# A change to a kernel

A Trainium2 kernel in Tile. Each change is traced through the code before it is run; then its result is given, and at the end why.

## The inputs

From the reference program:

~~~python
D_MODEL = 1024
BATCH = 1
SEQ = 512
DEPTH = 2
CHUNK = 64
N_MIXERS = 2
N_SB_LAYERS = (DEPTH + 1) // 2
N_TM_LAYERS = DEPTH // 2
SB_HEADS = 16
SB_HEAD_DIM = D_MODEL // SB_HEADS
SB_QBLOCK = 128
TM_CHUNK = 128
TM_GROUPS = 8
TM_GROUP_DIM = D_MODEL // TM_GROUPS
D_FF = -(-8 * D_MODEL // (3 * 256)) * 256
EPS = 1e-6
kernel_name = "hybrid_stickbreak_tokenmlp_swiglu"
_drawn_inputs = setup_inputs
def setup_inputs(seed: int = 0) -> dict:
    key = jax.random.key(seed)
    ks = jax.random.split(key, 24)
    D = D_MODEL
    def nrm(k, shape, s):
        return jax.random.normal(k, shape, jnp.float32) * s
    return {
        "x": nrm(ks[0], (BATCH, SEQ, D), 1.0),
        "c": nrm(ks[1], (BATCH, D), 1.0),
        "mix_ada_w": nrm(ks[2], (DEPTH, D, 3 * D), 0.5 * D ** -0.5),
        "mix_ada_b": nrm(ks[3], (DEPTH, 3 * D), 0.02),
        "mix_pre_g": 1.0 + nrm(ks[4], (DEPTH, D), 0.02),
        "mix_post_g": 1.0 + nrm(ks[5], (DEPTH, D), 0.02),
        "sb_w_qkv": nrm(ks[6], (N_SB_LAYERS, D, 3 * D), D ** -0.5),
        "sb_w_o": nrm(ks[7], (N_SB_LAYERS, D, D), D ** -0.5),
        "tm_w_in": nrm(ks[8], (N_TM_LAYERS, D, 2 * D), D ** -0.5),
        "tm_ln_g": 1.0 + nrm(ks[9], (N_TM_LAYERS, D), 0.02),
        "tm_w_s": nrm(ks[10], (N_TM_LAYERS, TM_GROUPS, TM_CHUNK, TM_CHUNK), TM_CHUNK ** -0.5),
        "tm_b_s": 1.0 + nrm(ks[11], (N_TM_LAYERS, TM_GROUPS, TM_CHUNK), 0.02),
        "tm_w_out": nrm(ks[12], (N_TM_LAYERS, D, D), D ** -0.5),
        "ffn_ada_w": nrm(ks[13], (DEPTH, D, 3 * D), 0.5 * D ** -0.5),
        "ffn_ada_b": nrm(ks[14], (DEPTH, 3 * D), 0.02),
        "ffn_pre_g": 1.0 + nrm(ks[15], (DEPTH, D), 0.02),
        "ffn_post_g": 1.0 + nrm(ks[16], (DEPTH, D), 0.02),
        "ffn_w_gate": nrm(ks[17], (DEPTH, D, D_FF), D ** -0.5),
        "ffn_w_up": nrm(ks[18], (DEPTH, D, D_FF), D ** -0.5),
        "ffn_w_down": nrm(ks[19], (DEPTH, D_FF, D), D_FF ** -0.5),
    }
def setup_inputs(seed=0):
    import zlib
    import numpy as np
    out = dict(_drawn_inputs(seed))
    spreads = {}
    factors = {'mix_pre_g': 5.84,
     'mix_post_g': 6.536,
     'tm_ln_g': 59.49,
     'tm_b_s': 52.241,
     'ffn_pre_g': 5.039,
     'ffn_post_g': 22.288}
    for name, (base, spread) in spreads.items():
        noise = np.random.default_rng([zlib.crc32(name.encode()), seed]).standard_normal(out[name].shape)
        drawn = base * np.exp(spread * noise) if base else spread * noise
        out[name] = __import__('jax').numpy.asarray(drawn.astype(out[name].dtype))
    for name, factor in factors.items():
        out[name] = (out[name] * factor).astype(out[name].dtype)
    return out
~~~

## The kernel

This version passes the check below. Parts that the changes do not touch are left out, as marked.

~~~python
from contextlib import ExitStack
import numpy as np
import concourse.bass as bass
import concourse.tile as tile
from concourse import mybir
from concourse._compat import with_exitstack
F32 = mybir.dt.float32
F32R = mybir.dt.float32r
AF = mybir.ActivationFunctionType
ALU = mybir.AluOpType
P = 128
T = 512
NT = T // P
D = 1024
KD = D // P
DFF = 2816
KF = DFF // P
NPAIR = 8
EPS = 1e-6
@with_exitstack
def trunk(ctx: ExitStack, tc: tile.TileContext, A: dict, out: bass.AP):
    nc = tc.nc
    consts = ctx.enter_context(tc.tile_pool(name="consts", bufs=1))
    wraw = ctx.enter_context(tc.tile_pool(name="wraw", bufs=2))
    wpool = ctx.enter_context(tc.tile_pool(name="wpool", bufs=5))
    adas = ctx.enter_context(tc.tile_pool(name="adas", bufs=1))
    npool = ctx.enter_context(tc.tile_pool(name="npool", bufs=2))
    small = ctx.enter_context(tc.tile_pool(name="small", bufs=4))
    s4 = ctx.enter_context(tc.tile_pool(name="s4", bufs=28))
    dram = ctx.enter_context(tc.tile_pool(name="dram", bufs=1, space=bass.MemoryType.DRAM))
    psum = ctx.enter_context(tc.tile_pool(name="psum", bufs=1, space=bass.MemoryType.PSUM))
    uid = [0]
    last_sqrt = [None]
    last_act = [None]
    def nm(s):
        uid[0] += 1
        return f"{s}_{uid[0]}"
    def slot(dt, name, a=2, b=512):
        return s4.tile([P, a, b], dt, tag="s4", name=nm(name))
    def bank(name, tag="b"):
        return psum.tile([P, 512], F32, tag=tag, bufs=6 if tag == "b" else 2, name=nm(name))
    dve, act = nc.vector, nc.scalar
    pe = {"prev": None, "chain": False}
    def pe_op(b):
        if pe["chain"] and pe["prev"] is not None:
            order(b, pe["prev"])
        pe["prev"] = b
    def order(b, before):
        tc.add_manual_dep(
            b.ins, before.ins.name,
            mybir.DependencyInfo(mybir.DependencyClass.NoSync, mybir.DependencyReason.DATA),
            reason="order",
        )
    def mm(o, l, r, start, stop, after=None):
        b = nc.tensor.matmul(o, l, r, start=start, stop=stop, skip_group_check=True)
        pe_op(b)
        if after is not None:
            order(b, after)
    last_tp = [None]
    def transpose(o, i):
        last_tp[0] = nc.tensor.transpose(o, i, ident)
        pe_op(last_tp[0])
    def mm3(o, lh, ll, rh, rl, start, stop):
        mm(o, lh, rh, start, False)
        mm(o, lh, rl, False, False)
        mm(o, ll, rh, False, stop)
    def load(dst, src):
        nc.sync.dma_start(out=dst, in_=src)
    def split(hi, lo, src, hi_dve=False):
        if hi_dve:
            dve.tensor_copy(hi, src)
        else:
            act.activation(hi, src, AF.Copy)
        dve.tensor_tensor(lo, src, hi.bitcast(F32), ALU.subtract)
    stream = []
    got = []
    turn = [-1]
    wpools = [(wpool, 5)]
    fwork = {}
    raws = []
    def wload():
        src, a, b, key = stream[len(raws)]
        if src is None:
            raws.append(block_loads(key[1]))
            return
        raw = wraw.tile([P, a, b], F32, tag="raw", name=nm("raw"))
        load(raw[:], src)
        raws.append(raw)
    def wemit():
        n = len(got)
        src, a, b, key = stream[n]
        if len(raws) == n:
            wload()
        if src is None:
            if len(raws) == n + 1 < len(stream) and stream[n + 1][0] is None:
                wload()
            got.append(blocks(*raws[n]))
            return
        raw = raws[n]
        h, l = wtile(a, b)
        split(h[:], l[:], raw[:])
        got.append((h, l))
    def wtile(a, b):
        turn[0] = (turn[0] + 1) % sum(c for _, c in wpools)
        pool = wpools[0][0] if turn[0] < wpools[0][1] else wpools[1][0]
        return (
            pool.tile([P, a, b], F32R, tag="wh", name=nm("wh")),
            pool.tile([P, a, b], F32R, tag="wl", name=nm("wl")),
        )
    def block_loads(idx):
        x = wraw.tile([P, KD, P], F32, tag="raw", name=nm("rawx"))
        y = fwork["raw"].tile([P, KD, P], F32, tag="raw2", name=nm("rawy"))
        load(x[:], A["wx"][idx])
        load(y[:], A["wy"][idx])
        return x, y
    def blocks(xr, yr):
        fp = fwork["pool"]
        x = wtile(KD, P)
        split(x[0][:], x[1][:], xr[:])
        b21 = [fp.tile([P, 4, P], F32R, tag=f"b21{i}", name=nm("b21")) for i in range(2)]
        split(b21[0][:], b21[1][:], yr[:, 0:4, :])
        f13 = fp.tile([P, KD, P], F32, tag="f13", name=nm("f13"))
        dve.tensor_tensor(
            f13[:].rearrange("p (a k) f -> p a (k f)", a=2),
            xr[:].rearrange("p (a k) f -> p a (k f)", a=2),
            yr[:, 4:8, :].rearrange("p (a k) f -> p a (k f)", a=1).to_broadcast([P, 2, 512]),
            ALU.add,
        )
        t13 = wtile(KD, P)
        split(t13[0][:], t13[1][:], f13[:])
        f24 = fp.tile([P, KD, P], F32, tag="f24", bufs=1, name=nm("f24"))
        dve.tensor_tensor(f24[:, 0:4, :], f13[:, 0:4, :], xr[:, 4:8, :], ALU.add)
        dve.tensor_tensor(f24[:, 4:8, :], f24[:, 0:4, :], yr[:, 0:4, :], ALU.add)
        t24 = wtile(KD, P)
        split(t24[0][:], t24[1][:], f24[:])
        def half(t, i):
            return lambda k: (t[0][:, 4 * i + k, :], t[1][:, 4 * i + k, :])
        return {
            "B11": half(x, 0), "B22": half(x, 1), "B21": half(b21, 0),
            "T1": half(t13, 0), "T3": half(t13, 1), "T2": half(t24, 0), "T4": half(t24, 1),
        }
    taken = [0]
    def wget(src, look=3):
        n = taken[0]
        taken[0] += 1
        while len(got) < min(n + 1 + look, len(stream)):
            wemit()
        assert stream[n][3] == src, (stream[n][3], src)
        return got[n]
    def wadd(key, a, b, *idx):
        ap = A[key]
        stream.append((ap[idx], a, b, (key,) + idx))
    NH = 3
    NU = 5
# ... lines 155 to 164 left out
    for k in range(KD):
        wadd("wo", 1, D, k)
    for l in range(2):
        for f in range(NH):
            wadd("wgu", 8, P, l, f, 0)
            wadd("wgu", 8, P, l, f, 1)
        for f in range(NH, KF):
            stream.append((None, 0, 0, ("blocks", (l, f - NH))))
        for f in range(KF):
            wadd("wdown", 1, D, l, f)
# ... lines 175 to 184 left out
    st0 = tc.tile_pool(name="st0", bufs=1)
    stp = st0.__enter__()
    def ada0_raw(b, q):
        nk, n = (4, 256) if b < 2 else (2, 512)
        raw = stp.tile([P, nk, n], F32, tag="ra", bufs=8, name=nm("ada0"))
        load(raw[:], A["ada0s"][b, q] if b < 2 else A["ada0p"][b - 2, q])
        return raw
    cT = consts.tile([P, KD], F32, name="cT")
    load(cT[:], A["c"])
    x0, a0 = [], []
    for tt in range(NT):
        xt = slot(F32, "x0", 1, 1024)
        load(xt[:, 0, :], A["x"][tt * P : (tt + 1) * P, :])
        x0.append(xt[:, 0, :])
        if tt == 0:
            identt = consts.tile([P, P], F32, name="identt")
            load(identt[:], A["consts"][:, 0, :])
            cols = consts.tile([P, 4, KD], F32, name="cols")
            load(cols[:], A["cols"])
        elif tt == 3:
            a0.extend(ada0_raw(0, q) for q in range(2))
    wload()
    a1 = [ada0_raw(1, q) for q in range(2)]
    wload()
    ident = identt[:]
    ones_r = consts.tile([P, P], F32R, name="ones")[:]
    epsb = consts.tile([P, 1], F32, name="epsb")
    dve.memset(epsb[:], EPS)
    oneb = consts.tile([P, 1], F32, name="oneb")
    dve.memset(oneb[:], 1.0)
    sc = consts.tile([P, KD], F32, name="sc")
    last_act[0] = act.activation(sc[:], cT[:], AF.Silu)
    with tc.issue_after(last_act[0].ins):
        nc.scalar.preload_act_table_set("sqrt_and_others")
    lng = cols[:, 3, :]
    def ada_stt(acc, w, kk):
        dve.scalar_tensor_tensor(
            acc, w, sc[:, kk : kk + 1], acc, ALU.mult, ALU.add
        )
    ada = {}
    class Bg:
        def __init__(self, *parts, slots=False):
            self.slots = slots
            self.bank = lambda: bank("adaps", "p")
            self.parts = [
                (n, int(s), int(s) + (n != "G"), {"G": 2, "A": 1, "B": 0}[n]) for n, s in parts
            ]
            self.gen = self.run()
        def run(self):
            for name, at, s, part in self.parts:
                acc = slot(F32, name, 1, D)[:, 0, :]
                ada[name, at] = acc
                nc.gpsimd.memset(acc, 0.0)
                load(acc[0:1, :], A["adab"][s, part])
                for k in range(KD):
                    if self.slots:
                        raw = slot(F32, "rawada", 1, D)[:, 0, :]
                    else:
                        raw = fwork["raw"].tile([P, D], F32, tag="raw2", name=nm("rawada"))[:]
                    load(raw, A["ada"][s, part, k])
                    if self.slots:
                        yield
                    ada_stt(acc, raw, k)
                    if not self.slots:
                        yield
            for name, at, s, part in self.parts:
                acc = ada[name, at]
                if part:
                    row = A["pre_g"] if part == 1 else A["post_g"]
                    g = slot(F32, "g", 1, D)[:, 0, :]
                    load(g, row[s : s + 1, :].to_broadcast([P, D]))
                for b in range(2):
                    c = slice(b * 512, (b + 1) * 512)
                    h = adas.tile([P, 512], F32R, tag="acch", name=nm("acch"))
                    l = adas.tile([P, 512], F32R, tag="accl", name=nm("accl"))
                    split(h[:], l[:], acc[:, c])
                    yield
                    yield
                    ps = self.bank()
                    mm(ps[:], ones_r, h[:], True, False, last_tp[0])
                    mm(ps[:], ones_r, l[:], False, True)
                    if part == 0:
                        act.activation(acc[:, c], ps[:], AF.Copy)
                    elif part == 1:
                        dve.scalar_tensor_tensor(acc[:, c], ps[:], 1.0, g[:, c], ALU.add, ALU.mult)
                    else:
                        dve.tensor_tensor(acc[:, c], ps[:], g[:, c], ALU.mult)
        def step(self, n=1):
            while n and next(self.gen, self) is not self:
                n -= 1
            return n
    def rms(part, first=None):
        bias = epsb
        if first is not None:
            bias = small.tile([P, 1], F32, tag="ss", name=nm("ss"))
            dve.tensor_scalar(bias[:], first, 1.0 / D, EPS, ALU.mult, ALU.add)
        sd = small.tile([P, 1], F32, tag="sd", name=nm("sd"))
        last_sqrt[0] = act.activation(sd[:], part, AF.Sqrt, bias=bias[:], scale=1.0 / D)
        r = small.tile([P, 1], F32, tag="r", name=nm("r"))
        return sd, r
    def new_hT():
        return [
            (slot(F32R, "hTh"), slot(F32R, "hTl")) for _ in range(KD // 2)
        ]
    def hTk(hT, k, lo, n):
        h, l = hT[k // 2]
        return h[:, k % 2, lo : lo + n], l[:, k % 2, lo : lo + n]
    def hB(hT, k, lo, n):
        h, l = hT[lo // 256, k // 4]
        lo %= 256
        return h[:, k % 4, lo : lo + n], l[:, k % 4, lo : lo + n]
    def boundary(s, tt, y, xin, hT, S, tag):
        halves = [slice(0, 512), slice(512, D)]
        sq = [small.tile([P, 1], F32, tag=f"sq{hf}", name=nm("sq")) for hf in range(2)]
        t = npool.tile([P, D], F32, tag="n", name=nm("t"))
        for hf, c in enumerate(halves):
            act.activation(junk[:, c], y[hf][:], AF.Square, accum_out=sq[hf][:])
            if hf == 1:
                sd, r2 = rms(sq[1][:], sq[0][:])
            dve.tensor_tensor(t[:, c], y[hf][:], ada["G", s][:, c], ALU.mult)
        dve.reciprocal(r2[:], sd[:])
        x = xin(tt)
        if s == 3:
            for c in halves:
                dve.scalar_tensor_tensor(x[:, c], t[:, c], r2[:, 0:1], x[:, c], ALU.mult, ALU.add)
                load(out[tt * P : (tt + 1) * P, c], x[:, c])
            return
        dve.scalar_tensor_tensor(x[:], t[:], r2[:, 0:1], x[:], ALU.mult, ALU.add)
        xd[tt] = dram.tile([P, D], F32, tag=f"x{tt}", bufs=2, name=nm("xd"))
        nc.gpsimd.dma_start(out=xd[tt][:], in_=x)
        sx = small.tile([P, 1], F32, tag="sx", name=nm("sx"))
        act.activation(junk[:], x[:], AF.Square, accum_out=sx[:])
        sd, r1 = rms(sx[:])
        dve.tensor_tensor(t[:], x[:], ada["A", s], ALU.mult)
        dve.reciprocal(r1[:], sd[:])
        dve.scalar_tensor_tensor(t[:], t[:], r1[:, 0:1], ada["B", s], ALU.mult, ALU.add)
        late = []
        for q in range(2):
            ps = bank("tp", tag)
            for k in range(4):
                kk = q * 4 + k
# ... lines 326 to 338 left out
    def sums(S, tt, a):
# ... lines 340 to 345 left out
        f, g = [npool.tile([P, 2, 4, P], F32, tag="n", name=nm("fs")) for _ in range(2)]
        c0, c1 = [S["c", q][:, :, c] for q in range(2)]
        def part(n, f):
            split(S[n][0][:, :, c], S[n][1][:, :, c], f)
        dve.tensor_tensor(f[:, 0], c0, a[0], ALU.subtract)
# ... lines 351 to 358 left out
    def x_load(tt):
        t = slot(F32, "x", 1, D)[:, 0, :]
        load(t, xd[tt][:] if tt in xd else A["x"][tt * P : (tt + 1) * P, :])
        return t
    def out_proj(s, nk, get_act, wkey, J, bg, hT, nxt=(), pre=None, S=None, steps=0, bg2=None):
        last = 0 if steps else 3
        mid = min(nk - J, -(-8 * len(bg.parts) // steps) + 1) if steps else None
        yp = None
        y = [[None, None] for _ in range(NT)]
        def step(k, tt, a, w, halves=(0, 1)):
            for hf in halves:
                if k == 0 or k == mid and tt == last:
                    y[tt][hf] = bank("y", "p" if tt == last else "b")
                mm3(
                    y[tt][hf][:],
                    a[0][:, tt * P : (tt + 1) * P], a[1][:, tt * P : (tt + 1) * P],
                    w[0][:, 0, hf * 512 : (hf + 1) * 512],
                    w[1][:, 0, hf * 512 : (hf + 1) * 512],
                    k == 0 or k == mid and tt == last, k == nk - 1 or k + 1 == mid and tt == last,
                )
# ... lines 379 to 429 left out
    def sqrt_table():
        with tc.issue_after(last_act[0].ins):
            nc.scalar.preload_act_table_set("sqrt_and_others")
    bg = Bg("G0", "A0", "B0")
    b1 = consts.tile([P, KD], F32, name="b1")
    dve.tensor_scalar(b1[:], cols[:, 0, :], 1.0, None, ALU.add)
    xhT = [slot(F32, "xhT") for _ in range(4)]
    def norm0(tt):
        xt = x0[tt]
        junk = npool.tile([P, D], F32, tag="n", name=nm("junk"))
        sx = small.tile([P, 1], F32, tag="sx", name=nm("sx"))
        act.activation(junk[:], xt, AF.Square, accum_out=sx[:])
        sd, r1 = rms(sx[:])
        dve.reciprocal(r1[:], sd[:])
        dve.tensor_scalar(xt, xt, r1[:, 0:1], None, ALU.mult)
# ... lines 445 to 459 left out
    V = [[slot(F32, "V") for _ in range(2)] for _ in range(2)]
    def v_step(vb, hf, k, w):
        for part in range(2):
            v_part(vb, k, w, part)
    def v_part(vb, k, w, part):
        for tt in range(NT):
            h = hTk(hT, k, tt * P, P)[part]
            for e in range(2 - part):
                mm(
                    vb[tt][:], h, w[e][:, k % 2, :], k == 0 and part + e == 0,
                    k == KD - 1 and part == 1,
                )
    def v_evac(vb, hf):
        for tt in range(NT):
            act.activation(V[hf][tt // 2][:, tt % 2, :], vb[tt][:], AF.Copy)
    onec = oneb[:, 0:1]
    def ada0_sum(raws, n, nk, tag="acch"):
        acc = adas.tile([P, 512], F32, tag=tag, name=nm("acc"))
        nc.gpsimd.memset(acc[:, :n], 0.0)
        for q, raw in enumerate(raws):
            for k in range(nk):
                ada_stt(acc[:, :n], raw[:, k, :], q * nk + k)
        return acc
    def cols0(acc, n):
        ps = bank("ab0", "p")
        for i in range(n):
            mm(ps[:, i : i + 1], acc[:, i * P : (i + 1) * P], onec, True, True)
        return ps
    def h0(ps, i, k):
        Ac = small.tile([P, 1], F32, tag="Ac", name=nm("Ac"))
        Bc = small.tile([P, 1], F32, tag="Bc", name=nm("Bc"))
        dve.tensor_scalar(
            Ac[:], ps[:, i : i + 1], b1[:, k : k + 1], cols[:, 2, k : k + 1], ALU.add, ALU.mult
        )
        dve.tensor_scalar(Bc[:], ps[:, i + 1 : i + 2], cols[:, 1, k : k + 1], None, ALU.add)
        xk = xhT[k // 2][:, k % 2, :]
        h, l = hTk(hT, k, 0, T)
        act.activation(h, xk, AF.Identity, scale=Ac[:], bias=Bc[:])
        act.activation(xk, xk, AF.Identity, scale=Ac[:], bias=Bc[:])
        dve.tensor_tensor(l, xk, h.bitcast(F32), ALU.subtract)
    wv0, wqk0 = [], []
    def qk0_step(k):
        for w, pb in zip(wqk0, (pq0, pk0)):
            h, l = hTk(hT, k, 0, T)
            mm3(pb[:], w[0][:, k, :], w[1][:, k, :], h, l, k == 0, k == KD - 1)
# ... lines 505 to 507 left out
    acc = ada0_sum(a0, 256, 4)
    wv0.append(wget(("wv", 0, 0), 0))
    a2 = [ada0_raw(2, q) for q in range(4)]
    h0(cols0(acc, 2), 0, 0)
    acc = ada0_sum(a1, 256, 4, "accl")
    wqk0.append(wget(("wqk", 0, 0), 0))
    vb = [bank("v0") for _ in range(NT)]
    pq0, pk0 = bank("pq"), bank("pk")
    v_part(vb, 0, wv0[0], 0)
    h0(cols0(acc, 2), 0, 1)
    v_part(vb, 0, wv0[0], 1)
    wqk0.append(wget(("wqk", 0, 1), 0))
    wload()
    acc = ada0_sum(a2, 512, 2)
    for b in range(1, 4):
        if b > 1:
            v_step(vb, 0, 2 * b - 2, wv0[b - 1])
        qk0_step(2 * b - 2)
        an = [ada0_raw(b + 2, q) for q in range(4)] if b < 3 else []
        if b == 1:
            v_step(vb, 0, 1, wv0[0])
        ps = cols0(acc, 4)
        h0(ps, 0, 2 * b)
        wv0.append(wget(("wv", 0, b), 0))
        h0(ps, 2, 2 * b + 1)
        if b < 3:
            wload()
            acc = ada0_sum(an, 512, 2, ("acch", "accl")[b % 2])
        if b > 1:
# ... lines 537 to 539 left out
        v_step(vb, 0, k, wv0[3])
        qk0_step(k)
    cc = stp.tile([P, P], F32, name="cc")
    load(cc[:], A["consts"][:, 2, :])
    act.activation(ones_r, cc[:], AF.Copy)
    st0.__exit__(None, None, None)
    fwork["raw"] = ctx.enter_context(tc.tile_pool(name="wraw2", bufs=2))
    v_evac(vb, 0)
    o8 = []
    with tc.tile_pool(name="att", bufs=1) as att, tc.tile_pool(name="att2", bufs=4) as att2:
        qk = {}
        def evac_q(i, pq):
            q = slot(F32R, "q")
            act.activation(q[:, 0, :], pq[:], AF.Copy, scale=0.125)
            dve.scalar_tensor_tensor(
                q[:, 1, :], pq[:], 0.125, q[:, 0, :].bitcast(F32), ALU.mult, ALU.subtract
            )
            qk[i] = [q]
        def evac_k(i, pk):
            kt = slot(F32R, "k")
            split(kt[:, 0, :], kt[:, 1, :], pk[:])
            qk[i].append(kt)
        early = {"y": {3: [None, None], 2: [None, None]}, "w": []}
        def filler():
            for i in range(1, NPAIR):
                for e, evac in enumerate((evac_q, evac_k)):
                    pb = bank("pqk", "p")
                    w = wget(("wqk", i, e))
                    for k in range(KD):
                        h, l = hTk(hT, k, 0, T)
                        mm3(pb[:], w[0][:, k, :], w[1][:, k, :], h, l, k == 0, k == KD - 1)
                        if k == KD - 1:
                            evac(i, pb)
                        yield
            bg.step(99)
            early["w"].extend(wget(("wo", k)) for k in range(NEARLY))
            for tt, y in early["y"].items():
                tok = slice(tt * P, (tt + 1) * P)
                for k, w in enumerate(early["w"]):
                    for hf in range(2):
                        if k == 0:
                            y[hf] = bank("y", "p" if tt == 3 else "b")
                        c = slice(hf * 512, (hf + 1) * 512)
                        mm3(
                            y[hf][:], o8[k][:, 0, tok], o8[k][:, 1, tok],
                            w[0][:, 0, c], w[1][:, 0, c], k == 0, False,
                        )
                        yield
        NEARLY = 4
        FIRST = (4, 4, 6)
        FILLS = (2, 3, 2, 2, 2, 2, 3)
        LAST = (1, 2, 1, 1, 1, 1, 1), (3, 0, 2, 0, 2, 3, 0)
        fgen = filler()
        def fill(n, at=None):
            for j in range(n):
                next(fgen, None)
                if j == at:
                    bg.step(1)
        tri = att.tile([P, T + 4], F32, name="tri")
        nc.gpsimd.memset(tri[:], 0.0)
        nc.gpsimd.memset(tri[:, :1], 1.0)
        load(tri[:, 1 : P + 1], A["consts"][:, 1, :])
        left = att.tile([P, 2, T + 4], F32, name="left")
        nc.gpsimd.memset(left[:], 1.0)
        def attend(i):
            weights = {}
            vc = slice(i % 4 * P, (i % 4 + 1) * P)
            vhf = i // 4
            def layout(js):
                offs, N = {}, 0
                for j in js:
                    offs[j] = N
                    N += T - P * j
                return offs, N
            def scores(js):
                q, kt = qk[i]
                offs, N = layout(js)
                for j in js:
                    o, n = offs[j], T - P * j
                    js_ = slice(j * P, (j + 1) * P)
                    for t, (a, b) in enumerate(((0, 0), (0, 1), (1, 0))):
                        for h in range(2):
                            r = slice(64 * h, 64 * h + 64)
                            mm(
                                zb[h][:, o : o + n], q[r, a, js_], kt[r, b, j * P : T],
                                j == js[0] and t == 0, t == 2,
                            )
                wide = js[0] != 2
                g = att.tile(
                    [P, 2, T + 4 if wide else 260], F32, tag=f"ga{wide}",
                    bufs=3 if wide else 1, name=nm("ga"),
                )
                with tc.issue_after(table.ins):
                    for h in range(2):
                        last_act[0] = act.activation(g[:, h, :N], zb[h][:, :N], AF.Sigmoid, scale=-1.0)
                for h in range(2):
                    for e, j in enumerate(js):
                        o, n = offs[j], T - P * j
                        dve.tensor_tensor_scan(
                            left[:, h, o + 1 : o + e + 1 + n], g[:, h, o - e : o + n],
                            tri[:, 1 - e : n + 1], 1.0, ALU.mult, ALU.max,
                        )
                M = N + len(js) - 1
                dve.tensor_tensor(g[:, :, :M], left[:, :, :M], left[:, :, 1 : M + 1], ALU.subtract)
                for e, j in enumerate(js):
                    weights[j] = (g, offs[j] + e)
            turned = {}
            def flip(blocks, h):
                ps = tw[h]
                n = 0
                for jj, js in blocks:
                    for j in js:
                        g, o = weights[j]
                        o += (jj - j) * P
                        transpose(ps[:, n : n + P], g[:, h, o : o + P])
                        n += P
                ar = att2.tile([P, T], F32, tag="ar", name=nm("ar"))
                act.activation(ar[:, :n], ps[:, :n], AF.Copy)
                turned[blocks[0][0], h] = ar
            def values(blocks, stop):
                start = blocks is LATE
                n = 0
                for jj, js in blocks:
                    w = len(js) * P
                    for h in range(2):
                        lane = slice(64 * h, 64 * h + 64)
                        mm(
                            avs[i % 2][lane, js[0] * P : js[0] * P + w],
                            V[vhf][jj // 2][:, jj % 2, vc][:, lane],
                            turned[blocks[0][0], h][:, n : n + w],
                            start and n == 0, stop and jj == 3,
                        )
                    n += w
            def finish():
                o = slot(F32R, "o")
                o8.append(o)
                split(o[:, 0, :], o[:, 1, :], avs[i % 2][:])
            return scores, flip, values, finish
        with tc.issue_after(last_sqrt[0].ins):
            table = nc.scalar.preload_act_table_set("sigmoid_and_others")
        pe["chain"] = True
        evac_q(0, pq0)
        evac_k(0, pk0)
        B31, B2, B0 = (3, 1), (2,), (0,)
        LATE = ((2, (2,)), (3, (2, 3)))
        EARLY = ((0, (0,)), (1, (0, 1))), ((2, (0, 1)), (3, (0, 1)))
        vb = [bank("v1") for _ in range(NT)]
        zb = [bank("z") for _ in range(2)]
        bg.bank = lambda: zb[0]
        cur = attend(0)
        for k in range(KD):
            if k % 2 == 0:
                wv = wget(("wv", 1, k // 2))
            v_step(vb, 1, k, wv)
            if k in (1, 4):
                cur[0](B31 if k == 1 else B2)
            bg.step(1)
        v_evac(vb, 1)
        tw = [bank("tw") for _ in range(2)]
        avs = [bank("av") for _ in range(2)]
        fill(3, 1)
        cur[0](B0)
        for n in FIRST:
            fill(n, 1)
        for i in range(NPAIR):
            scores, flip, values, finish = cur
            more = i + 1 < NPAIR
            F = iter(FILLS if i < 6 else LAST[i - 6])
            flip(LATE, 0)
            flip(LATE, 1)
            fill(next(F))
            if more:
                cur = attend(i + 1)
                cur[0](B31)
            fill(next(F), 1)
            values(LATE, False)
            fill(next(F))
            flip(EARLY[0], 0)
            flip(EARLY[0], 1)
            fill(next(F), 1)
            if more:
                cur[0](B2)
            fill(next(F), 1)
            values(EARLY[0], False)
            flip(EARLY[1], 0)
            flip(EARLY[1], 1)
            fill(next(F))
            if more:
                cur[0](B0)
            fill(next(F), 1)
            values(EARLY[1], True)
            finish()
        for _ in fgen:
            pass
        bg.step(99)
        pe["chain"] = False
    wpool2 = ctx.enter_context(tc.tile_pool(name="wpool2", bufs=1))
    wpools.append((wpool2, 1))
    def act_split(src):
        t = slot(F32R, "as")
        split(t[:, 0, :], t[:, 1, :], src)
        return t[:, 0, :], t[:, 1, :]
    jpool = ctx.enter_context(tc.tile_pool(name="jpool", bufs=1))
    junk = jpool.tile([P, D], F32, name="junk")
    fpool = ctx.enter_context(tc.tile_pool(name="fpool", bufs=2))
    fwork["pool"] = fpool
    class Ffn:
        def __init__(self, s, li, hT, S):
            self.s, self.li, self.hT, self.S = s, li, hT, S
            self.act = []
            self.ws = {}
        def w(self, f, look):
            if f not in self.ws:
                self.ws[f] = [wget(("wgu", self.li, f, e), look) for e in range(2)]
            return self.ws[f]
        def unit(self, f, lo, n, look=3):
            w = self.w(f, look)
            g = bank("gu")
            gp, up = g[:, :n], g[:, n:]
            for pb, ww in ((gp, w[0]), (up, w[1])):
# ... lines 760 to 762 left out
            def evac():
                if f // 2 == len(self.act):
                    self.act.append(slot(F32, "act"))
                st = fpool.tile([P, 768], F32, tag="e", name=nm("silu"))
                last_act[0] = act.activation(st[:, :n], gp, AF.Silu)
                dve.tensor_tensor(
                    self.act[f // 2][:, f % 2, lo : lo + n], st[:, :n], up, ALU.mult
                )
            return evac
        def first(self):
            return [lambda f=f: self.unit(f, 0, 256, 2) for f in range(NH)]
        def seven(self, f):
            W = wget(("blocks", (self.li, f - NH)), 1)
            R1, R2, R3 = [bank(n)[:, :256] for n in ("r1", "r2", "r3")]
            S = {n: (lambda k, t=self.S[n]: (t[0][:, k, :], t[1][:, k, :])) for n in "1234"}
            S["A11"] = lambda k: hB(self.hT, k, 0, 256)
            S["A12"] = lambda k: hB(self.hT, k + 4, 0, 256)
            S["A22"] = lambda k: hB(self.hT, k + 4, 256, 256)
            def product(o, a, b, start, stop):
                for k in range(4):
                    h, l = S[a](k)
                    wh, wl = W[b](k)
                    mm3(o, wh, wl, h, l, start and k == 0, stop and k == 3)
            e = fpool.tile([P, 3, 256], F32, tag="e", name=nm("e"))
            gu = npool.tile([P, 2, T], F32, tag="n", name=nm("gu"))
            lo, hi = slice(0, 256), slice(256, T)
            s1, u1, s5 = [e[:, i, :] for i in range(3)]
            product(R1, "A11", "B11", True, False)
            act.activation(s1, R1, AF.Copy)
            product(R2, "A12", "B21", True, True)
            dve.tensor_tensor(gu[:, 0, lo], R2, s1, ALU.add)
            product(R3, "1", "T1", True, False)
            act.activation(s5, R3, AF.Copy)
            product(R1, "2", "T2", False, False)
            act.activation(u1, R1, AF.Copy)
            product(R3, "4", "B22", False, True)
            dve.tensor_tensor(gu[:, 1, lo], R3, u1, ALU.subtract)
            product(R1, "3", "T3", False, False)
            dve.tensor_tensor(gu[:, 1, hi], s5, R1, ALU.subtract)
            def rest():
                product(R1, "A22", "T4", False, True)
                act.activation(gu[:, 0, lo], gu[:, 0, lo], AF.Silu)
                last_act[0] = act.activation(gu[:, 0, hi], R1, AF.Silu)
                if f // 2 == len(self.act):
                    self.act.append(slot(F32, "act"))
                dve.tensor_tensor(
                    self.act[f // 2][:, f % 2, :], gu[:, 0, :], gu[:, 1, :], ALU.mult
                )
            return rest
        def run(self, bg0, bg, bg2, steps, nhT, nxt, nS=None):
            for f in range(NH):
                self.unit(f, 256, 256)()
            for f in range(NH, KF):
                self.seven(f)()
                if f % 3:
                    bg0.step(1)
            bg0.step(99)
            out_proj(
                self.s, KF, lambda k: act_split(self.act[k // 2][:, k % 2, :]),
                lambda k: ("wdown", self.li, k), 4, bg, nhT, nxt, None, nS, steps, bg2,
            )
# ... lines 824 to 833 left out
        def evac():
            if m // 2 == len(u4):
                u4.append(slot(F32, "u"))
            last_act[0] = act.activation(
                u4[m // 2][:, m % 2, lo : lo + n], ub[:, :n], AF.Gelu_apprx_tanh
            )
        return evac
    uw = {}
    STEPS = 2
    def u_first(hT, ms):
        ev = []
        for m in ms:
            uw[m] = wget(("win_u", m), 1)
            ev.append(u_unit(hT, m, 0, 256, uw[m]))
        return lambda: [e() for e in ev]
    def gmlp(bg, hT, nhT, nS, nxt):
        wsr = wraw.tile([P, KD, P], F32, tag="raw", name="wsr")
# ... lines 851 to 861 left out
        def v_mm(vb, tt, k, w):
            a, b = hB(hT, k, tt * P, P)
            mm3(vb[tt][:], a, b, w[0][:, k % 2, :], w[1][:, k % 2, :], k == 0, k == KD - 1)
        def v_gelu(vb, tt, hf):
            act.activation(
                vt[tt][:, 0, hf * 512 : (hf + 1) * 512], vb[tt][:], AF.Gelu_apprx_tanh
            )
# ... lines 869 to 886 left out
        st = small.tile([P, NT, 2, 6], F32, tag="bns", bufs=1, name=nm("bns"))
        mv = small.tile([P, NT, 2], F32, tag="mv", bufs=1, name=nm("mv"))
# ... lines 889 to 895 left out
        sd = small.tile([P, NT], F32, tag="sd4", bufs=1, name=nm("sd4"))
        act.activation(sd[:], mv[:, :, 1], AF.Sqrt, bias=epsb[:])
        r = small.tile([P, NT], F32, tag="r4", bufs=1, name=nm("r4"))
# ... lines 899 to 906 left out
        def mix(m):
# ... lines 908 to 915 left out
            t = fpool.tile([P, 768], F32, tag="e", name=nm("svt"))[:, :T]
# ... lines 917 to 925 left out
        pre = {"w": [], "y": {0: [None, None], 3: [None, None]}}
        def part(k):
            w = wget(("wout", k), 2)
            pre["w"].append(w)
# ... lines 930 to 961 left out
def _layout(i):
    f = np.ascontiguousarray
    def fout(w):
        m = w.shape[1] // P
        return w.reshape(KD, P, m, P).transpose(2, 1, 0, 3)
    def blocks(a, b):
        return (
            np.concatenate([a[:, :, :4], b[:, :, 4:]], 2),
            np.concatenate([a[:, :, 4:], b[:, :, :4]], 2),
        )
    def slabs(w):
        return w.reshape(-1, P, 1, w.shape[1])
    def vhalf(w):
        return w.reshape(4, 2, P, 2, 512).transpose(3, 0, 2, 1, 4)
# ... lines 976 to 991 left out
    ada, adab = [], []
# ... lines 993 to 1027 left out
def kernel(**inputs):
# ... lines 1029 to 1033 left out
    for k, v in _layout(i).items():
        arrays["in_" + k] = v
        aps[k] = nc.dram_tensor("in_" + k, v.shape, mybir.dt.from_np(v.dtype), kind="ExternalInput").ap()
    out = nc.dram_tensor("out_0", (T, D), F32, kind="ExternalOutput").ap()
# ... lines 1038 to 1042 left out
~~~

## The check

Each version is built for the chip and then run in the instruction-level simulator with its race detector on. The run must end, and the outputs must be finite and agree with the reference within bounds. A version can fail by a data race, a semaphore race, a deadlock, NaN or inf, wrong values, a read of memory that it has not written, or a refusal by the build. The simulator fills memory that was never written with NaN and refuses most reads of bytes that still belong to an earlier tile. Tile gives a tile its slot at its first write; tiles of one tag take their slots in the order in which the code first writes them, while other ready work may be reordered; a deadlock over slots is found when the kernel is built.

## Change 1, to the kernel above

~~~diff
--- before.py
+++ after.py
@@ -39,8 +39,21 @@
         return s4.tile([P, a, b], dt, tag="s4", name=nm(name))
     def bank(name, tag="b"):
         return psum.tile([P, 512], F32, tag=tag, bufs=6 if tag == "b" else 2, name=nm(name))
-    dve, act = nc.vector, nc.scalar
+    act = nc.scalar
     pe = {"prev": None, "chain": False}
+    class Written:
+        def __init__(self, engine):
+            self.engine, self.prev, self.chain = engine, None, False
+        def __getattr__(self, name):
+            f = getattr(self.engine, name)
+            def call(*a, **k):
+                b = f(*a, **k)
+                if self.chain and self.prev is not None:
+                    order(b, self.prev)
+                self.prev = b
+                return b
+            return call
+    dve = Written(nc.vector)
     def pe_op(b):
         if pe["chain"] and pe["prev"] is not None:
             order(b, pe["prev"])
@@ -97,6 +110,8 @@
             got.append(blocks(*raws[n]))
             return
         raw = raws[n]
+        if dve.chain and len(raws) == n + 1 and stream[n + 1][0] is not None:
+            wload()
         h, l = wtile(a, b)
         split(h[:], l[:], raw[:])
         got.append((h, l))
@@ -230,6 +245,13 @@
                 (n, int(s), int(s) + (n != "G"), {"G": 2, "A": 1, "B": 0}[n]) for n, s in parts
             ]
             self.gen = self.run()
+            self.todo = [(s, part, k) for _, _, s, part in self.parts for k in range(KD)]
+            self.raws = []
+        def ahead(self, n):
+            while len(self.raws) < n:
+                raw = fwork["raw"].tile([P, D], F32, tag="raw2", name=nm("rawada"))[:]
+                load(raw, A["ada"][self.todo.pop(0)])
+                self.raws.append(raw)
         def run(self):
             for name, at, s, part in self.parts:
                 acc = slot(F32, name, 1, D)[:, 0, :]
@@ -239,11 +261,11 @@
                 for k in range(KD):
                     if self.slots:
                         raw = slot(F32, "rawada", 1, D)[:, 0, :]
+                        load(raw, A["ada"][s, part, k])
+                        yield
                     else:
-                        raw = fwork["raw"].tile([P, D], F32, tag="raw2", name=nm("rawada"))[:]
-                    load(raw, A["ada"][s, part, k])
-                    if self.slots:
-                        yield
+                        self.ahead(1 + (k + 1 < KD or name != self.parts[-1][0]))
+                        raw = self.raws.pop(0)
                     ada_stt(acc, raw, k)
                     if not self.slots:
                         yield
@@ -546,18 +568,33 @@
     fwork["raw"] = ctx.enter_context(tc.tile_pool(name="wraw2", bufs=2))
     v_evac(vb, 0)
     o8 = []
-    with tc.tile_pool(name="att", bufs=1) as att, tc.tile_pool(name="att2", bufs=4) as att2:
+    with tc.tile_pool(name="att", bufs=1) as att, tc.tile_pool(name="att2", bufs=6) as att2:
         qk = {}
+        own = [slice(0, 64), slice(64, P)]
+        qlow = att.tile([P, 2, 2, T], F32R, name="qlow")
+        for h in range(2):
+            nc.gpsimd.memset(qlow[own[1 - h], :, h, :].bitcast(F32), 0.0)
         def evac_q(i, pq):
             q = slot(F32R, "q")
-            act.activation(q[:, 0, :], pq[:], AF.Copy, scale=0.125)
-            dve.scalar_tensor_tensor(
-                q[:, 1, :], pq[:], 0.125, q[:, 0, :].bitcast(F32), ALU.mult, ALU.subtract
-            )
+            for h in range(2):
+                act.activation(q[own[h], h, :], pq[own[h], :], AF.Copy, scale=0.125)
+            for h in range(2):
+                dve.scalar_tensor_tensor(
+                    qlow[own[h], i % 2, h, :], pq[own[h], :], 0.125,
+                    q[own[h], h, :].bitcast(F32), ALU.mult, ALU.subtract,
+                )
+            for h in range(2):
+                act.activation(q[own[1 - h], h, :], pq[own[h], :], AF.Copy, scale=0.125)
             qk[i] = [q]
         def evac_k(i, pk):
             kt = slot(F32R, "k")
-            split(kt[:, 0, :], kt[:, 1, :], pk[:])
+            for h in range(2):
+                act.activation(kt[own[h], h, :], pk[own[h], :], AF.Copy)
+            for h in range(2):
+                dve.tensor_tensor(
+                    kt[own[1 - h], h, :], pk[own[h], :], kt[own[h], h, :].bitcast(F32),
+                    ALU.subtract,
+                )
             qk[i].append(kt)
         early = {"y": {3: [None, None], 2: [None, None]}, "w": []}
         def filler():
@@ -571,8 +608,7 @@
                         if k == KD - 1:
                             evac(i, pb)
                         yield
-            bg.step(99)
-            early["w"].extend(wget(("wo", k)) for k in range(NEARLY))
+            early["w"].extend(wget(("wo", k), 0) for k in range(NEARLY))
             for tt, y in early["y"].items():
                 tok = slice(tt * P, (tt + 1) * P)
                 for k, w in enumerate(early["w"]):
@@ -587,8 +623,10 @@
                         yield
         NEARLY = 4
         FIRST = (4, 4, 6)
-        FILLS = (2, 3, 2, 2, 2, 2, 3)
-        LAST = (1, 2, 1, 1, 1, 1, 1), (3, 0, 2, 0, 2, 3, 0)
+        FILLS = ((2, 3, 2, 3, 2, 3, 1),) * 5 + (
+            (2, 2, 2, 2, 2, 2, 0), (1, 2, 1, 2, 1, 1, 0), (3, 0, 2, 0, 2, 1, 0),
+        )
+        SUMS = ((0, 1, 0, 1, 0, 0, 0),) * 6 + ((1, 1, 1, 1, 1, 1, 0), (1, 0, 1, 0, 1, 1, 0))
         fgen = filler()
         def fill(n, at=None):
             for j in range(n):
@@ -614,16 +652,18 @@
             def scores(js):
                 q, kt = qk[i]
                 offs, N = layout(js)
-                for j in js:
-                    o, n = offs[j], T - P * j
-                    js_ = slice(j * P, (j + 1) * P)
-                    for t, (a, b) in enumerate(((0, 0), (0, 1), (1, 0))):
-                        for h in range(2):
-                            r = slice(64 * h, 64 * h + 64)
-                            mm(
-                                zb[h][:, o : o + n], q[r, a, js_], kt[r, b, j * P : T],
-                                j == js[0] and t == 0, t == 2,
-                            )
+                for h in range(2):
+                    for j in js:
+                        o, n = offs[j], T - P * j
+                        js_ = slice(j * P, (j + 1) * P)
+                        mm(
+                            zb[h][:, o : o + n], q[:, h, js_], kt[:, h, j * P : T],
+                            j == js[0], False,
+                        )
+                        mm(
+                            zb[h][:, o : o + n], qlow[:, i % 2, h, js_], kt[:, h, j * P : T],
+                            False, True,
+                        )
                 wide = js[0] != 2
                 g = att.tile(
                     [P, 2, T + 4 if wide else 260], F32, tag=f"ga{wide}",
@@ -655,29 +695,28 @@
                         n += P
                 ar = att2.tile([P, T], F32, tag="ar", name=nm("ar"))
                 act.activation(ar[:, :n], ps[:, :n], AF.Copy)
-                turned[blocks[0][0], h] = ar
-            def values(blocks, stop):
-                start = blocks is LATE
-                n = 0
-                for jj, js in blocks:
-                    w = len(js) * P
-                    for h in range(2):
-                        lane = slice(64 * h, 64 * h + 64)
-                        mm(
-                            avs[i % 2][lane, js[0] * P : js[0] * P + w],
-                            V[vhf][jj // 2][:, jj % 2, vc][:, lane],
-                            turned[blocks[0][0], h][:, n : n + w],
-                            start and n == 0, stop and jj == 3,
-                        )
-                    n += w
+                turned[blocks, h] = ar
+            def values():
+                for blocks in (LATE, *EARLY):
+                    n = 0
+                    for jj, js in blocks:
+                        w = len(js) * P
+                        for h in range(2):
+                            mm(
+                                av[own[h], js[0] * P : js[0] * P + w],
+                                V[vhf][jj // 2][:, jj % 2, vc][:, own[h]],
+                                turned[blocks, h][:, n : n + w],
+                                blocks is LATE and n == 0, blocks is EARLY[1] and jj == 3,
+                            )
+                        n += w
             def finish():
                 o = slot(F32R, "o")
                 o8.append(o)
-                split(o[:, 0, :], o[:, 1, :], avs[i % 2][:])
+                split(o[:, 0, :], o[:, 1, :], av[:])
             return scores, flip, values, finish
         with tc.issue_after(last_sqrt[0].ins):
             table = nc.scalar.preload_act_table_set("sigmoid_and_others")
-        pe["chain"] = True
+        pe["chain"] = dve.chain = True
         evac_q(0, pq0)
         evac_k(0, pk0)
         B31, B2, B0 = (3, 1), (2,), (0,)
@@ -685,7 +724,7 @@
         EARLY = ((0, (0,)), (1, (0, 1))), ((2, (0, 1)), (3, (0, 1)))
         vb = [bank("v1") for _ in range(NT)]
         zb = [bank("z") for _ in range(2)]
-        bg.bank = lambda: zb[0]
+        bg.bank = None
         cur = attend(0)
         for k in range(KD):
             if k % 2 == 0:
@@ -696,43 +735,37 @@
             bg.step(1)
         v_evac(vb, 1)
         tw = [bank("tw") for _ in range(2)]
-        avs = [bank("av") for _ in range(2)]
-        fill(3, 1)
+        av = bank("av")
+        spare = bank("spare")
+        bg.bank = lambda: spare
+        fill(6, 1)
         cur[0](B0)
         for n in FIRST:
             fill(n, 1)
         for i in range(NPAIR):
             scores, flip, values, finish = cur
             more = i + 1 < NPAIR
-            F = iter(FILLS if i < 6 else LAST[i - 6])
-            flip(LATE, 0)
-            flip(LATE, 1)
-            fill(next(F))
             if more:
                 cur = attend(i + 1)
-                cur[0](B31)
-            fill(next(F), 1)
-            values(LATE, False)
-            fill(next(F))
-            flip(EARLY[0], 0)
-            flip(EARLY[0], 1)
-            fill(next(F), 1)
-            if more:
-                cur[0](B2)
-            fill(next(F), 1)
-            values(EARLY[0], False)
-            flip(EARLY[1], 0)
-            flip(EARLY[1], 1)
-            fill(next(F))
-            if more:
-                cur[0](B0)
-            fill(next(F), 1)
-            values(EARLY[1], True)
+            F = iter(zip(FILLS[i], SUMS[i]))
+            def rest():
+                n, sums = next(F)
+                fill(n)
+                bg.step(sums)
+            for group, js in zip((LATE, *EARLY), (B31, B2, B0)):
+                flip(group, 0)
+                flip(group, 1)
+                rest()
+                if more:
+                    cur[0](js)
+                rest()
+            values()
             finish()
+            rest()
         for _ in fgen:
-            pass
+            bg.step(1)
         bg.step(99)
-        pe["chain"] = False
+        pe["chain"] = dve.chain = False
     wpool2 = ctx.enter_context(tc.tile_pool(name="wpool2", bufs=1))
     wpools.append((wpool2, 1))
     def act_split(src):
~~~

### Trace

1. The hunks in order.
- `Written` wraps `nc.vector`; while `dve.chain` is set, each DVE instruction gets a NoSync edge to the previous one.
- `wemit`: one extra `wload()` ahead during attention; tag `raw`, 2 slots.
- `Bg.todo`, `raws`, `ahead`: `raw2` loads (2 slots) run one ahead.
- `att2` bufs 4 to 6; new F32R tile `qlow` [P,2,2,T], half zeroed by GpSimd through an F32 view.
- `evac_q`, `evac_k`: 64-partition writes into `q`, `qlow`, `kt`, some shifted by 64 partitions.
- `filler`: `bg.step(99)` removed, `wo` fetched with look 0.
- New `FILLS`, `SUMS`.
- `scores`: two K=128 matmuls per (h, j) into `zb[h]`.
- `values` merged, a single `av` bank; `turned` keyed by `blocks`.
- `bg.bank` is None, later `spare`; `fill(6, 1)`; main loop reordered.

2. Space. `qlow` is 2·2·512·4 = 8192 bytes per partition; two more `ar` slots are 4096. During attention the pools `wpool2` (8192), `jpool` (4096) and `fpool` are not yet open. `fpool` holds `e` 2×3072, `b210` and `b211` 2×2048 each, `f13` 8192, `f24` 4096, 26624 in all. The later phase holds 38912. Attention holds `tri` 2064, `left` 4128, `ga` 12384 + 2080, `ar` 12288, `qlow` 8192, 41136 in all, 2224 above the later phase. Base: `s4` 114688, `wpool` 40960, `wraw` 8192, `wraw2` 8192, `npool` 8192, `adas` 4096, `consts` about 1300, `small` under 2000: about 187600. Total about 228700?

3. That total needs resolving against the passing code. The later phase of the passing code is 187600 + 38912 = about 226500, so the budget cannot be 208 KiB (212992) and must be near the full 229376. A tighter count of the small pools, at 32 bytes per padded small tile: `consts` has `identt` 512, `ones` 512, `cols` 128, and `cT`, `epsb`, `oneb`, `sc`, `b1` at 32 each, 1312. `small` has eight printed 4-slot tags (`ss`, `sd`, `r`, `sq0`, `sq1`, `sx`, `Ac`, `Bc`) 1024, plus `bns` 192 and three at 32, 1312. Base 184320 + 2624 = 186944. Attention padded: 2080 + 4128 + 12384 + 2080 + 12288 + 8192 = 41152. Sum 228096, which is 1280 under 229376 and 2240 over the passing peak of 225856. The exact limit is not printed; the fit is narrow but not refuted.

4. Score arithmetic. For h=0, `q[:,0]` holds q_hi on rows 0–63 and, from the last copies, q_hi again on rows 64–127. `kt[:,0]` holds k_hi on 0–63 and k_lo on 64–127. The first matmul gives q_hi·k_hi + q_hi·k_lo. `qlow[:, i%2, 0]` holds q_lo on 0–63 and zeros on 64–127, giving q_lo·k_hi. For h=1 the halves mirror. All 128 rows of `q` and `kt` are written for both h; the memset `qlow[own[1 - h], :, h, :]` covers the other half for both parities. The three terms of the old code are all present.

5. Written-bits. For (3,1): `offs` {3:0, 1:128}. The first matmul starts and clears the bank; its partner adds; j=1 finds clear bits on columns 128–511, overwrites, then adds. The Trainium skill, "PSUM — Partial Sum Buffer", gives this idiom for disjoint columns. In `values`, h=0 starts on quadrants 0–1 and h=1 on quadrants 2–3; LATE writes columns 256–511, jj=2 first covering 256–383 and jj=3 adding there and overwriting 384–511; EARLY covers 0–255 likewise. The order matches the old one.

6. Operand legality. In `evac_k` the DVE inputs are `pk[own[h]]` (PSUM) and `kt[own[h]]` (SBUF): one SBUF input, same start partition, output shifted by 64. The Trainium skill, "VectorE: DVE Perf Modes", restricts the start partitions of SBUF inputs only. The ScalarE copy from PSUM partitions 0–63 to SBUF 64–127 starts on quadrant boundaries; the Trainium skill does not say whether it is refused. `qlow` is read by a float32r matmul, while half of it is written as F32 by a GpSimd memset. The passing code obtains `ones_r` by `act.activation(ones_r, cc[:], AF.Copy)` from a loaded constant rather than by memset, which hints at a rule on producers of F32R operands. The explicit `.bitcast(F32)` makes the memset itself a plain F32 write; whether the consumer is checked, the Trainium skill does not say. This stays open.

7. `bg.bank = None`. Eight `bg.step(1)` calls occur in the v loop; the first phase has 24 yields, so no bank is requested there. Further steps: `fill(6,1)` 1, FIRST 3, total 12. SUMS give 2 per pair for i=0..5, total 24 after i=5. i=6 gives 6, i=7 gives 4; the second phase has 12 yields, the rest drained at the end. `spare` is set long before.

8. `raw2` slots. `ahead(2)` holds at most two unread tiles: the first trip loads k=0,1 and pops 0; the next loads 2 into the slot freed by `ada_stt` of 0, traced earlier. On the last part's k=7 it is `ahead(1)`, with one present, so `todo` is popped exactly 24 times. With `slots=True` nothing uses it. `raw`: the extra `wload` holds n and n+1; n−1 was split earlier. If `len(raws)` is already n+2 the condition is false.

9. Filler count. 7·2·8 = 112 yields. Before the loop: 6+14 = 20, so pair 1 (16 yields) is evacuated before `cur[0](B31)` at i=0. Each of i=0..4 adds 16: 100 after i=4. Pair i+1 is needed at 16(i+1): pair 6 at 96 by i=5 start (100), pair 7 at 112 by i=6 start (100+12 = 112). Exact. `evac_q(i+2)` writes parity i%2 after pair i's scores were traced in the previous trip. i=6 runs 8 early steps on `o8[0..3]`, tt=3, two `p` banks; i=7 runs 8 on tt=2.

10. PSUM tag `b`, 6 slots: `zb` 2, `tw` 2, `av`, `spare`: full. At i=7 no scores are issued, so `zb` is released after the last sigmoid in i=6, and since `bg.bank` no longer uses `zb[0]`, the tt=2 banks take those two. First writes: `tw` at i=0, `av` at the end of i=0, `spare` at i=6, after `vb` frees. The second Bg phase takes `s4` slots for `g`; `hT` is released by then after yield 112.

11. `ga` slots. LATE uses weights of j=2,3; B31's tile also serves j=1 until EARLY[1]. At trip i, live wide tiles: B31(i), B0(i), new B31(i+1): 3. The narrow tile B2(i) is read only in LATE, before B2(i+1) is written. B0(i+1) comes after flip EARLY[1], freeing both. Six `ar` tiles match bufs=6, and `values` reads them all before the next trip's copies. `av` is read by `finish` before the next `values`; Tile orders the bank.

12. DVE chain. It follows trace order, as PE does, and every slot release traced above precedes its reuse, so no cycle appears. `out_proj`, `boundary`, `_layout` are partly left out; `wo` look 0 only delays emission.

13. No certain fault was found. Possible ones, all at build: the F32R operand written by an F32 memset, the partition-shifted writes, the space margin of about 1280 bytes. The riskiest new access is `qlow[:, i % 2, h, js_]`, closed for values by the memset and the filler count of step 9. The forecast is a pass, with build refusal as the main alternative.

Verdict before the run: it passes the check (chance of passing: 62 in 100).

### Result

The version passed the check. It also gave the right result on a Trainium2 chip.

## Why change 1 passed

A near version deadlocked:

~~~text
DeadlockException: Deadlock detected!
Tile acch_327_1978 (needed by I-1980, InstActivation from kernel.py::86) is waiting for a slot of tag 'acch' of pool 'adas' (bufs=1); all of that tag's slots are held by acch_322_1936.
Tile rawy_455_2638 (needed by I-2640, InstDMACopy from kernel.py::81) is waiting for a slot of tag 'raw2' of pool 'wraw2' (bufs=2); all of that tag's slots are held by rawy_441_2609, rawy_443_2613.
Tile raw_313_1886 (needed by I-1887, InstDMACopy from kernel.py::81) is waiting for a slot of tag 'raw' of pool 'wraw' (bufs=2); all of that tag's slots are held by raw_307_1874, raw_310_1880.
[cut]
~~~

From that version to this one:

~~~diff
--- before.py
+++ after.py
@@ -609,5 +609,5 @@
                             evac(i, pb)
                         yield
-            early["w"].extend(wget(("wo", k)) for k in range(NEARLY))
+            early["w"].extend(wget(("wo", k), 0) for k in range(NEARLY))
             for tt, y in early["y"].items():
                 tok = slice(tt * P, (tt + 1) * P)
@@ -624,5 +624,7 @@
         NEARLY = 4
         FIRST = (4, 4, 6)
-        FILLS = ((2, 3, 2, 3, 2, 3, 1),) * 6 + ((1, 2, 1, 1, 1, 2, 1), (3, 0, 2, 0, 2, 3, 0))
+        FILLS = ((2, 3, 2, 3, 2, 3, 1),) * 5 + (
+            (2, 2, 2, 2, 2, 2, 0), (1, 2, 1, 2, 1, 1, 0), (3, 0, 2, 0, 2, 1, 0),
+        )
         SUMS = ((0, 1, 0, 1, 0, 0, 0),) * 6 + ((1, 1, 1, 1, 1, 1, 0), (1, 0, 1, 0, 1, 1, 0))
         fgen = filler()
~~~

The deciding rule comes from the code and the message: a tile waits for a free slot of its tag, and `dve.chain` queues every later DVE instruction behind it. Tags `wh` and `wl` have 5 slots during attention. `wget(("wo", k), 0)` leaves four `wo` pairs live.

With look 3, k=3 emits up to `wo` 6, seven pairs. The split of `wo` 5 needs the slot of `wo` 0, which the tt=2 `mm3` still reads eight yields later. That matmul is PE-chained behind `mm(ps[:], ones_r, l[:], False, True)`, whose `l` comes from a subtract chained behind the stalled split. The same subtract reads `acch_322_1936`, so `acch_327_1978` waits. `raw_307_1874` and `raw_310_1880` are, counting the `nm` numbers back from `acch_322`, the raw tiles of `wo` 5 and 6, never split, which blocks `raw_313_1886`. The kernel before the change also had look 3, but no DVE chain, so a stalled split kept its `raw` slot but held back no later DVE work of the attention.

The `FILLS` rows close a second cycle that the cut message does not show. The near rows reach 116 after i=5 and yield 121 at the fourth `rest()` of i=6. There the tt=2 bank needs a seventh `b` slot before the last scores free `zb`. The new rows end i=6 at 120. Either hunk alone: not run. The deadlock was found at build, so no program reached a chip.

The trace in hindsight. Steps 9 and 10 decided half of it: 112 yields at the start of i=6, 120 at its end, so the tt=2 banks come after `zb` is freed. Step 12 is false in "`wo` look 0 only delays emission": it holds live `wo` pairs at 4 of 5 slots, against 7 with look 3. The `wh` and `wl` slots were never counted, so "no cycle appears" was unproven, and step 13 ranked `qlow` above this risk. Step 3 guessed the space limit and could not count any tags in the left-out lines. The build and the chip run settle the space fit, the F32 memset of `qlow` and the partition-shifted writes of step 6.

To carry over. When a change chains an engine's instructions in trace order, count the live tiles of every tag that engine writes, look-ahead fetches included, against the tag's slots. A write that waits for a slot now blocks everything traced after it on that engine.
